# A change to a kernel

A Trainium2 kernel in raw Bass. Each change is traced through the code before it is run; then its result is given, and at the end why.

## The inputs

From the reference program:

~~~python
D_MODEL = 1024
BATCH = 1
SEQ = 512
DEPTH = 2
N_MIXERS = 2
N_A_LAYERS = (DEPTH + 1) // 2
N_B_LAYERS = DEPTH // 2
GDN_HEADS = 8
GDN_DK = 128
GDN_DV = 128
GDN_CONV = 4
GDN_CHUNK = 64
GDN_HK = GDN_HEADS * GDN_DK
GDN_HV = GDN_HEADS * GDN_DV
GDN_IN = 2 * GDN_HK + 2 * GDN_HV + 2 * GDN_HEADS
GDN_CONV_CH = 2 * GDN_HK + GDN_HV
DSW_GROUPS = ((128, 1), (512, 4), (2048, 16))
DSW_N_GROUPS = len(DSW_GROUPS)
DSW_HEADS = 8
DSW_DH = 64
DSW_HG = DSW_HEADS * DSW_DH
DSW_IN = 3 * DSW_N_GROUPS * DSW_HG
REL_BUCKETS = 32
REL_MAX_DIST = 2048
REL_HEADS = DSW_N_GROUPS * DSW_HEADS
FFN_HIDDEN = -(-8 * D_MODEL // (3 * 256)) * 256
RMS_EPS = 1e-6
HEAD_DIM = 64
ROPE_THETA = 10000.0
NORM_EPS = 1e-6
NEG = -1e30
BRANCH_W = D_MODEL // 2
N_BRANCH = 4
NSA_HEADS = BRANCH_W // HEAD_DIM
NSA_KV = 2
NSA_R = NSA_HEADS // NSA_KV
CMP_LEN = 32
CMP_STRIDE = 16
CMP_HIDDEN = 256
SEL_LEN = 64
SEL_TOPK = 16
NSA_WINDOW = 512
SEL_Q_CHUNK = 32
FORCE_BONUS = 1e3
SWA_KV = 2
Q_BLOCK = 128
def setup_inputs(seed=0):
    out = dict(first_inputs(seed))
    for name, value in second_inputs(seed + 1).items():
        if name != "x":
            out[name + "_2"] = value
    return out
def setup_inputs(seed=0):
    import zlib
    import numpy as np
    out = dict(_drawn_inputs(seed))
    spreads = {}
    factors = {'norm_mix': 2.973,
     'gdn_out_norm': 4.472,
     'dsw_q_norm': 27.738,
     'dsw_k_norm': 21.986,
     'swa_sinks_2': 200.0,
     'conv_b_2': 200.0,
     'conv_ln_b_2': 200.0,
     'ffn_conv_b_2': 69.671,
     'norm_ffn': 6.61,
     'rel_bias': 3.225,
     'norm_mix_pre_2': 4.893,
     'norm_mix_post_2': 28.946,
     'norm_ffn_pre_2': 13.969,
     'norm_ffn_post_2': 28.574,
     'nsa_cmp_pos_2': 60.165,
     'conv_ln_g_2': 64.0,
     'pool_scale_2': 11.294,
     'nsa_cmp_w1_2': 2.726}
    for name, (base, spread) in spreads.items():
        noise = np.random.default_rng([zlib.crc32(name.encode()), seed]).standard_normal(out[name].shape)
        drawn = base * np.exp(spread * noise) if base else spread * noise
        out[name] = jnp.asarray(drawn.astype(out[name].dtype))
    for name, factor in factors.items():
        out[name] = (out[name] * factor).astype(out[name].dtype)
    return out
~~~

## The kernel

This version passes the check below. Parts that the changes do not touch are left out, as marked.

~~~python
import math
from contextlib import ExitStack, contextmanager
import numpy as np
import concourse.bass as bass
from concourse import mybir
from concourse.alu_op_type import AluOpType as ALU
F32 = mybir.dt.float32
ACT = mybir.ActivationFunctionType
LOG_AND_EXP, GELU, SILU = 6, 11, 18
NEG_TOP = -3.0e38
AX = mybir.AxisListType
ds = bass.ds
P = 128
S = 512
D = 1024
KT = D // P
# ... lines 17 to 27 left out
WG, WH, WD = 3, 8, 64
# ... lines 29 to 104 left out
    def __init__(self, engine, sem, base=0):
        self.engine, self.sem, self.base, self.n = engine, sem, base, 0
# ... lines 107 to 124 left out
        self.slots = [sb(f"weight_slot{i}", [P, SLOT]) for i in range(2)]
# ... lines 126 to 137 left out
        self.ps = ctx.enter_context(nc.psum_tensor("psum", [P, 8, 512], F32))
# ... lines 139 to 149 left out
        bank, used = self.banks[self.turn], self.banks[1 - self.turn]
# ... lines 151 to 160 left out
def stream_weights(sp, c, steps, loads, loaded, done, first=0, ahead=0):
# ... lines 162 to 166 left out
def multiply_steps(pe, c, steps, dmas, loaded, done, freed, tiles, kt, weights, moving, ready=None, ready_from=0,
                   first=0, landed=0):
# ... lines 169 to 210 left out
        for part, c0, w in parts:
# ... lines 212 to 371 left out
        self.c, self.diagonal, self.gain, self.shift, self.bank = c, diagonal, gain, shift, bank
# ... lines 373 to 400 left out
        self.c, self.square, self.total, self.bank = c, square, total, bank
# ... lines 402 to 413 left out
        for j, part in enumerate(self.parts(pe)):
# ... lines 415 to 443 left out
        self.loaded, self.done, self.freed, self.before = loaded, done, freed, before
# ... lines 445 to 448 left out
    def sync(self, sp, ahead=0):
# ... lines 450 to 500 left out
class SevenProducts:
# ... lines 502 to 504 left out
    P1, P2, P6, P7, P4, P5, P3 = 0, 1, 2, 3, 4, 6, 7
# ... lines 506 to 513 left out
        self.loaded = sems[0:2]
        self.before = 0
        self.folded, self.half_done, self.done, self.combined, self.t_in, self.t_hidden, self.multiplied, self.link = sems[2:10]
# ... lines 517 to 528 left out
    def sync(self, sp, load_in, load_out, ahead=False):
# ... lines 530 to 549 left out
    def gpsimd(self, pool, whole=False, lead=False):
        c, nc = self.c, self.c.nc
        def fold(s, kc, before):
            b = lambda n: self.block(c.slots[s], n, kc)
            nc.gpsimd.tensor_tensor(b(self.S1), b(self.A21), b(self.A22), ALU.add).then_inc(self.folded, 1)
            pool.wait_ge(self.folded, before + 1)
            nc.gpsimd.tensor_tensor(b(self.S2), b(self.S1), b(self.A11), ALU.subtract).then_inc(self.folded, 1)
            pool.wait_ge(self.folded, before + 2)
            nc.gpsimd.tensor_tensor(b(self.S3), b(self.A11), b(self.A21), ALU.subtract).then_inc(self.folded, 1)
            pool.wait_ge(self.folded, before + 3)
            nc.gpsimd.tensor_tensor(b(self.S4), b(self.A12), b(self.S2), ALU.subtract).then_inc(self.folded, 1)
            pool.wait_ge(self.folded, before + 4)
# ... lines 562 to 619 left out
    def tensor(self, pe, ready, second_free=None, whole=False, lead=False):
        c, nc = self.c, self.c.nc
        late = whole or lead
        ORDER = ((self.P1, self.A11, "b11"), (self.P2, self.A12, "b21"), (self.P6, self.S2, "t2"), (self.P7, self.S3, "t3"),
                 (self.P4, self.A22, "t4"), (self.P5, self.S1, "t1"), (self.P3, self.S4, "b22"))
        def products(s, bank, hidden, k0, kc, begin, end, folds, first=False):
            for r, b, name in ORDER:
                if r == self.P6:
                    pe.wait_ge(self.folded, folds)
                if first and r in (self.P6, self.P7, self.P4):
                    pe.wait_ge(self.t_in, {self.P6: 2, self.P7: 4 if late else 3, self.P4: 3 if late else 4}[r])
# ... lines 631 to 711 left out
    def combine(self, dve, n, bank, half, full, c1, c2):
# ... lines 713 to 726 left out
        nc.vector.tensor_tensor(u2, u4, p(self.P6), ALU.add).then_inc(self.link, 1)
        dve.wait_ge(self.link, n * 4 + 2)
        nc.vector.tensor_tensor(u3, u2, p(self.P7), ALU.add).then_inc(self.link, 1)
# ... lines 730 to 732 left out
        nc.vector.tensor_tensor(u4, u2, p(self.P5), ALU.add).then_inc(self.link, 1)
# ... lines 734 to 821 left out
def swiglu(c, layer, ahead=None):
# ... lines 823 to 950 left out
def gdn_rows(c, layer, decay_rows, decay_cols, ring, w_ab, resets, scalars):
    nc = c.nc
    G, E, B = range(3)
    with c.stage(stacked=[P, S], work=[GH, 4, S], root=[P, S]) as (block, sems, stacked, work, root):
# ... lines 955 to 973 left out
        def _(pe):
# ... lines 975 to 981 left out
            last.then_inc(projected, 1)
# ... lines 983 to 995 left out
        def _(act):
# ... lines 997 to 1010 left out
            act.wait_ge(projected, 1)
# ... lines 1012 to 1019 left out
        def _(dve):
# ... lines 1021 to 1023 left out
            dve.wait_ge(projected, 1)
# ... lines 1025 to 1050 left out
class HeadProducts(SevenProducts):
    def __init__(self, c, sems):
        self.c = c
        self.loaded = sems[0:2]
        self.folded, self.half_done, self.done, self.combined, self.t_in, self.link = sems[2:8]
# ... lines 1056 to 1063 left out
    def fold(self, pool, n, pair):
        nc, b, at = self.c.nc, lambda j: self.block(self.c.slots[pair], j), n * 8 + 4 * pair
        nc.gpsimd.tensor_tensor(b(self.S1), b(self.A21), b(self.A22), ALU.add).then_inc(self.folded, 1)
        pool.wait_ge(self.folded, at + 1)
        nc.gpsimd.tensor_tensor(b(self.S2), b(self.S1), b(self.A11), ALU.subtract).then_inc(self.folded, 1)
        nc.gpsimd.tensor_tensor(b(self.S3), b(self.A11), b(self.A21), ALU.subtract).then_inc(self.folded, 1)
        pool.wait_ge(self.folded, at + 2)
        nc.gpsimd.tensor_tensor(b(self.S4), b(self.A12), b(self.S2), ALU.subtract).then_inc(self.folded, 1)
        pool.wait_ge(self.folded, at + 4)
# ... lines 1073 to 1080 left out
    def multiply(self, pe, n, pair, which, first=False):
        c, nc, at = self.c, self.c.nc, n * 8 + 4 * pair
        OPERANDS = {self.P1: (self.A11, "b11"), self.P2: (self.A12, "b21"), self.P6: (self.S2, "t2"), self.P7: (self.S3, "t3"),
                    self.P4: (self.A22, "t4"), self.P5: (self.S1, "t1"), self.P3: (self.S4, "b22")}
        for r in which:
# ... lines 1086 to 1093 left out
            if r == self.P5 and (not first or pair):
                pe.wait_ge(self.combined, at)
            if r in (self.P6, self.P7, self.P3):
                pe.wait_ge(self.folded, at + {self.P6: 2, self.P7: 3, self.P3: 4}[r])
            if first and not pair and r in (self.P6, self.P7, self.P4):
                pe.wait_ge(self.t_in, {self.P6: 2, self.P7: 3, self.P4: 4}[r])
            for k in range(KT // 2):
                last = nc.tensor.matmul(c.ps[:, r // 2, (r % 2) * self.HALF:(r % 2 + 1) * self.HALF],
                                        self.block(c.slots[pair], b)[:, k * P:(k + 1) * P], self.operand(False, name, k),
                                        start=(k == 0), stop=(k == KT // 2 - 1))
            if r == self.P4:
                last.then_inc(self.half_done, 1)
            if r == self.P3:
# ... lines 1107 to 1111 left out
    def combine_early(self, dve, n, pair, c1, c2):
# ... lines 1113 to 1119 left out
        nc.vector.tensor_tensor(u2, u4, p(self.P6), ALU.add).then_inc(self.link, 1)
        dve.wait_ge(self.link, at + 2)
        nc.vector.tensor_tensor(u3, u2, p(self.P7), ALU.add).then_inc(self.link, 1)
        dve.wait_ge(self.link, at + 3)
        self.put(c2, near, u3, p(self.P4))
    def combine_late(self, dve, n, pair, c1, c2):
# ... lines 1126 to 1129 left out
        nc.vector.tensor_tensor(u4, u2, p(self.P5), ALU.add).then_inc(self.link, 1)
        self.put(c2, far, u3, p(self.P5))
        dve.wait_ge(self.link, at + 4)
        self.put(c1, far, u4, p(self.P3))
def gdn_heads(c, st, decay_rows, decay_cols):
    nc = c.nc
    G, E, B = range(3)
    with c.stage(two_qkv=[P, 2, 3, S], root=[P, 2, S], picks=[BETA_ROWS.stop, 2, P], hot=[BETA_ROWS.stop, GH], chunkmask=[P, P]) as (
# ... lines 1138 to 1144 left out
        seven = HeadProducts(c, [sems[0], sems[1]] + sems[25:31])
        (P1, P2, P6, P7, P4, P5, P3) = (seven.P1, seven.P2, seven.P6, seven.P7, seven.P4, seven.P5, seven.P3)
# ... lines 1147 to 1160 left out
        def _(pe):
            def head(n, s, follow):
# ... lines 1163 to 1173 left out
                if follow:
                    seven.multiply(pe, n + 1, 0, (P6, P7, P4))
# ... lines 1176 to 1182 left out
                if follow:
                    seven.multiply(pe, n + 1, 0, (P5, P3))
# ... lines 1185 to 1195 left out
                if follow:
                    seven.multiply(pe, n + 1, 1, (P6, P7, P4, P5, P3))
# ... lines 1198 to 1206 left out
            for pair in range(2):
                seven.multiply(pe, 0, pair, (P1, P2, P6, P7, P4, P5, P3), first=True)
# ... lines 1209 to 1343 left out
def gdn_core(c, layer, st, tu, uu):
# ... lines 1345 to 1347 left out
    with c.stage(levels=[P, LEVELS, HC], masked=[P, 2, S], pairs=[P, 2, S], inner=[P, 2, S], scaled=[P, ADA_LATE, S],
                 stats=[P, 3, GH]) as (block, sems, levels, masked, pairs, inner, scaled, stats):
        normed, tile = scaled[:, 0:2, :], c.slots[1][:, :].rearrange("p (a k n) -> p a k n", a=2, k=KT // 2)
# ... lines 1351 to 1433 left out
        def _(pe):
# ... lines 1435 to 1577 left out
            with pe.Fori(0, KT // 2) as i:
                for s in range(2):
                    pe.wait_ge(out.loaded[s], i * 16 + 16)
                    pe.wait_ge(out.freed, i * 2 + (s + 1))
                    for k in range(GH):
                        if s == 0 and k % HALF == 0:
                            pe.wait_ge(gated, 2 * NCH - 1 + k // HALF)
                        last = nc.tensor.matmul(c.ps[:, 4 * s, :], out.tile(c.slots[s], GH)[:, k, :], og[:, k, :],
# ... lines 1586 to 1733 left out
def gated_deltanet(c, layer):
    nc = c.nc
    with ExitStack() as ctx:
# ... lines 1737 to 1748 left out
        gdn_core(c, layer, st, c.slots[0][:, :].rearrange("p (h a n) -> p h a n", h=GH, a=2), c.h[:, :, :])
# ... lines 1750 to 1755 left out
def window_part(c, engine, m, part, loaded):
    g, n, w = m // (WH // 2), m % (WH // 2), c.ins["dsw_w_in"][0, :, :]
    engine.dma_start(c.slots[m % 2][:, part * D:(part + 1) * D].rearrange("p (k n) -> p k n", k=KT),
                     columns(w, n * P + (part * WG + g) * WHG, P)).then_inc(loaded, 16)
class WindowProducts(SevenProducts):
# ... lines 1761 to 1779 left out
    def fold_early(self, pool, m):
        nc, b, at = self.c.nc, lambda j: self.block(self.c.slots[m % 2], j), 4 * (m - 1)
# ... lines 1782 to 1785 left out
    def fold_late(self, pool, m):
        nc, b, at = self.c.nc, lambda j: self.block(self.c.slots[m % 2], j), 4 * (m - 1)
# ... lines 1788 to 1791 left out
        bank, half = self.PLACE[r]
# ... lines 1793 to 1798 left out
    def multiply(self, pe, m, which):
        c, nc, at, g = self.c, self.c.nc, 4 * (m - 1), m // (WH // 2)
        OPERANDS = {self.P1: (self.A11, "b11"), self.P2: (self.A12, "b21"), self.P6: (self.S2, "t2"), self.P7: (self.S3, "t3"),
                    self.P4: (self.A22, "t4"), self.P5: (self.S1, "t1"), self.P3: (self.S4, "b22")}
        for r in which:
            b, name = OPERANDS[r]
            if r == self.P4:
                pe.wait_ge(self.combined, at + 1)
            if r == self.P3:
                pe.wait_ge(self.link, at + 3)
            if r in (self.P6, self.P7, self.P3):
                pe.wait_ge(self.folded, at + {self.P6: 2, self.P7: 3, self.P3: 4}[r])
            if r in (self.P6, self.P7, self.P4):
                sums = {self.P6: 2, self.P7: 3, self.P4: 4}[r]
# ... lines 1813 to 1816 left out
            for k in range(KT // 2):
                last = nc.tensor.matmul(self.product(r), self.block(c.slots[m % 2], b)[:, k * P:(k + 1) * P],
                                        self.moving(m, name, k), start=(k == 0), stop=(k == KT // 2 - 1))
            if r in (self.P1, self.P7, self.P5, self.P3):
                last.then_inc({self.P1: self.first_done, self.P7: self.half_done, self.P5: self.late_done, self.P3: self.done}[r], 1)
    def combine_early(self, dve, m, kept):
# ... lines 1823 to 1829 left out
        nc.vector.tensor_tensor(u2, u4, p(self.P6), ALU.add).then_inc(self.link, 1)
        dve.wait_ge(self.link, at + 2)
        nc.vector.tensor_tensor(u3, u2, p(self.P7), ALU.add).then_inc(self.link, 1)
    def combine_late(self, dve, m):
# ... lines 1834 to 1837 left out
        nc.vector.tensor_tensor(self.raw[:, 1, 0:self.HALF], u3, p(self.P4), ALU.add).then_inc(self.combined, 1)
        nc.vector.tensor_tensor(u4, u2, p(self.P5), ALU.add).then_inc(self.link, 1)
        nc.vector.tensor_tensor(self.raw[:, 1, self.HALF:S], u3, p(self.P5), ALU.add).then_inc(self.combined, 1)
        dve.wait_ge(self.link, at + 4)
        dve.wait_ge(self.done, m)
        nc.vector.tensor_tensor(self.raw[:, 0, self.HALF:S], u4, p(self.P3), ALU.add).then_inc(self.combined, 1)
def window_weights(c, engine, m, loaded):
    for part in (1, 0, 2):
# ... lines 1846 to 1849 left out
def window_attention(c, layer, scratch, biases, o_groups, neg_max, sums, tile):
    nc = c.nc
    NP = WH // 2
    NM, NR = WG * NP, WG * NP * TT
    with c.stage(square=[P, 2, S], root=[P, 2, 8], key_root=[P, S], q_two=[P, 2, S], k_two=[P, 2, S], v_rows=[P, 2, TT, P],
# ... lines 1855 to 1859 left out
        (w0, w1, projected, v_projected, squared, kept, summed, key_logged, logged, key_rooted, rooted, normed,
# ... lines 1861 to 1867 left out
        seven = WindowProducts(c, sems[38:47], h_of, work, qk_raw)
        (P1, P2, P6, P7, P4, P5, P3) = (seven.P1, seven.P2, seven.P6, seven.P7, seven.P4, seven.P5, seven.P3)
# ... lines 1870 to 1897 left out
        def _(sp):
# ... lines 1899 to 1915 left out
            for m in range(2, NM):
                if m == 2:
                    sp.wait_ge(projected, 2)
# ... lines 1919 to 1929 left out
        def _(pe):
            def weights(m, part, k):
                return c.slots[m % 2][:, (part * KT + k) * P:(part * KT + k + 1) * P]
            def project_keys(m, ks):
# ... lines 1934 to 1943 left out
                if ks[-1] == KT - 1:
                    last.then_inc(projected, 1)
            def project_queries(m):
                for k in range(KT):
                    last = nc.tensor.matmul(c.ps[:, Q, :], weights(m, Q, k), h_of[m // NP][:, k, :], start=(k == 0), stop=(k == KT - 1))
                last.then_inc(projected, 1)
# ... lines 1950 to 2035 left out
            seven.multiply(pe, 1, (P2, P6, P7, P4, P5, P3))
            for r in range(NR + 2):
                m, b = r // TT, r % TT
                if r < NR:
# ... lines 2040 to 2049 left out
                    if m + 2 < LAST:
                        if b == 0:
                            first_product(m + 2)
                        if b == 1:
                            seven.multiply(pe, m + 2, (P2, P6, P7))
                        if b == 2:
                            seven.multiply(pe, m + 2, (P4,))
                        if b == 3:
                            seven.multiply(pe, m + 2, (P5, P3))
# ... lines 2059 to 2064 left out
                if 1 <= r <= NR:
                    turn(r - 1)
        @block.scalar
        def _(act):
            def keep(m, part):
                if m in (0, LAST):
                    act.wait_ge(projected, 2 * (m == LAST) + part + 1)
# ... lines 2072 to 2125 left out
            for r in range(NR + 1):
                m, b = r // TT, r % TT
                if r < NR:
# ... lines 2129 to 2142 left out
        def _(dve):
# ... lines 2144 to 2198 left out
            for r in range(NR):
# ... lines 2200 to 2222 left out
def window_combine(c, o_groups, neg_max, sums, o):
    nc = c.nc
    WO = 8 * P
    with c.stage(order=[P, WO + 8], mine=[P, 2, TT, 2, WH, TT], weights=[P, WG, TT, WH], top=[P, TT, WH], total=[P, TT, WH],
                 wide=[P, 2, WG, TT, 2, 64], part=[P, 3, S]) as (block, sems, order, mine, weights, top, total, wide, part):
        (consts, masked, ordered, dve_link, differed, exped, weighed, widened, spread, scaled, added, pool_added, next_cleared, x_back) = sems[:14]
# ... lines 2229 to 2267 left out
        def _(act):
            act.wait_ge(differed, WG)
            nc.scalar.activation(weights[:, :, :, :], weights[:, :, :, :], ACT.Exp).then_inc(exped, 1)
            for pair in range(4):
                act.wait_ge(weighed, 1)
# ... lines 2273 to 2278 left out
        def _(dve):
# ... lines 2280 to 2305 left out
            nc.vector.tensor_tensor(flat, flat, total[:, :, :].rearrange("p b h -> p (b h)").unsqueeze(1).to_broadcast([P, WG, TT * WH]),
                                    ALU.mult).then_inc(weighed, 1)
# ... lines 2308 to 2320 left out
def first_out_weights(c, sp):
    for n in range(2):
        sp.dma_start(ProjectOut.tile(c.slots[n], WHG // P), out_weights(c, n)).then_inc(c.next_sems()[n], 16)
# ... lines 2324 to 2339 left out
def compressed_weights(c):
    return [slot[:, 3 * D:4 * D].rearrange("p (k n) -> p k n", k=KT) for slot in c.slots]
GROUPS = 2
QA0, QA1, KS, KW, VSW, KD, VD, QD0, QD1 = range(9)
NT = 9
STEPS = ((QA0, QA1), (KS, KW), (VSW, KD, VD), (QD0, QD1))
# ... lines 2346 to 2349 left out
DMAS = [sum(2 if t in HALVES else 1 for t in step) for step in STEPS]
LOAD0, LOAD1, KC_LOADED = 0, 1, 43
CONV_SUMS = slice(21, 26)
def attend_step(c, engine, layer, g, j, tiles, halves, wide, loaded):
    for i, t in enumerate(tiles):
        i = PLACE.get(t, i)
        tile = c.slots[j % 2][:, i * D:(i + 1) * D].rearrange("p (k n) -> p k n", k=KT)
# ... lines 2357 to 2362 left out
def first_attend_weights(c, sp, layer, done):
# ... lines 2364 to 2369 left out
    attend_step(c, sp, layer, 0, 0, STEPS[0], HALVES, WIDE, sems[LOAD0])
class AttendProducts(SevenProducts):
# ... lines 2372 to 2375 left out
        self.first_done, self.half_done, self.combined, self.h_summed, self.link, self.folded = sems
# ... lines 2377 to 2387 left out
    def fold_early(self, pool, q, slot):
        nc, b, at = self.c.nc, lambda j: self.block(self.c.slots[slot], j), 4 * q
# ... lines 2390 to 2393 left out
    def fold_late(self, pool, q, slot):
        nc, b, at = self.c.nc, lambda j: self.block(self.c.slots[slot], j), 4 * q
# ... lines 2396 to 2405 left out
    def multiply(self, pe, q, slot, far_free):
        c, nc, at = self.c, self.c.nc, 4 * q
        ORDER = ((self.P1, self.A11, "b11"), (self.P2, self.A12, "b21"), (self.P6, self.S2, "t2"), (self.P7, self.S3, "t3"),
                 (self.P4, self.A22, "t4"), (self.P5, self.S1, "t1"), (self.P3, self.S4, "b22"))
        if q:
            pe.wait_ge(self.combined, at)
        for r, b, name in ORDER:
            if r in (self.P6, self.P7, self.P3):
                pe.wait_ge(self.folded, at + {self.P6: 2, self.P7: 3, self.P3: 4}[r])
            if q == 0 and r in (self.P6, self.P7, self.P4):
                pe.wait_ge(self.h_summed, {self.P6: 2, self.P7: 3, self.P4: 4}[r])
            if r == self.P4 and far_free is not None:
                pe.wait_ge(*far_free)
            for k in range(KT // 2):
                last = nc.tensor.matmul(self.product(r), self.block(c.slots[slot], b)[:, k * P:(k + 1) * P], self.moving(name, k),
# ... lines 2421 to 2423 left out
            if r == self.P4:
                last.then_inc(self.half_done, 1)
        return last
    def combine_pair(self, dve, q, done, count, t):
# ... lines 2428 to 2434 left out
        nc.vector.tensor_tensor(u2, u4, p(self.P6), ALU.add).then_inc(self.link, 1)
        dve.wait_ge(self.link, at + 2)
        nc.vector.tensor_tensor(u3, u2, p(self.P7), ALU.add).then_inc(self.link, 1)
        dve.wait_ge(self.link, at + 3)
        nc.vector.tensor_tensor(c2[:, near], u3, p(self.P4), ALU.add).then_inc(self.combined, 1)
        dve.wait_ge(done, count)
        nc.vector.tensor_tensor(u4, u2, p(self.P5), ALU.add).then_inc(self.link, 1)
        nc.vector.tensor_tensor(c2[:, far], u3, p(self.P5), ALU.add).then_inc(self.combined, 1)
        dve.wait_ge(self.link, at + 4)
        nc.vector.tensor_tensor(c1[:, far], u4, p(self.P3), ALU.add).then_inc(self.combined, 1)
def attend(c, layer, gates, w1, o_nsa, o_swa, sums_in):
    nc, w_in = c.nc, c.ins["w_in_2"]
    BANK_OF = {QA0: 4, QA1: 5, KS: 0, KW: 1, VSW: 3, KD: 6, VD: 7, QD0: 6, QD1: 7}
# ... lines 2448 to 2455 left out
    NR, NSWA = len(rounds), TT
    RING = 3
    assert NR % RING == 2
# ... lines 2459 to 2475 left out
    with c.stage(w2=[P, 2, 2, 64], rope=[P, 2, S], band=[P, 2 * P], causal=[P, S],
                 cmpadd=[P, TT * NCMP], cmpmul=[P, TT * NCMP], sinks=[P, DEPTH * 8], minus_sinks=[P, DEPTH * 8],
                 raw=[P, NT, S], turned_q=[P, 7, S], cross=[P, 2, S], blocks=[P, CMP_LEN, 64], fold=[P, 64],
                 hidden=[P, 2, CMP_HID], hidden_t=[P, 2, 2, GROUPS * NCMP], k_all=[P, GROUPS * NCMP],
                 v_all=[NCMP, GROUPS, 64], k_cmp=[P, NCMP], v_cmp=[NCMP, 64], v_rows=[P, 2, TT, P],
                 probs=[P, RING, 2, S], probs_t=[P, 2, 2, TT, P], stats=[P, 4, RING, 2, TT], gate_w=[P, KT, 32],
                 gate_fold=[P, 24], work=[P, 3, S // 2], relay=[P, 8]) as (
            block, sems, w2, rope, band, causal, cmpadd, cmpmul, sinks, minus_sinks, raw, roped, cross, blocks, fold,
            hidden, hidden_t, k_all, v_all, k_cmp, v_cmp, v_rows, probs, probs_t, stats, gate_w, gate_fold, work, relay):
        (w0_loaded, w1_loaded, consts, projected, copied, crossed, turned_with_cos, rotated, v_turned, v_ready,
         blocks_ready, hid_done, hid_ready, cmp_done, cmp_ready, scored, masked, topped, maxed, exped, sink_ready,
         summed, inverse_ready, weighed, turned, turned_copied, attended, o_copied, sink_negated, whole_seen,
# ... lines 2488 to 2492 left out
        loaded = (w0_loaded, w1_loaded)
        seven = AttendProducts(c, sems[52:58], sums_in, work, raw)
        kc_weights = compressed_weights(c)
        after = c.next_sems()
        ahead = SevenSteps(c, after[CONV_SUMS], (after[LOAD0], after[LOAD1]), None, sums_in, None)
        assert (w0_loaded.num, w1_loaded.num, kc_loaded.num) == tuple(sems[i].num for i in (LOAD0, LOAD1, KC_LOADED))
        CONSTS = 16 * 9
        SWAP = 16 * 4
        FIRST = (16 * DMAS[0], 16 * DMAS[1])
        ROUND = (16 * (DMAS[0] + DMAS[2]), 16 * (DMAS[1] + DMAS[3]))
        @block.sync
        def _(sp):
            def load(g, j):
                sp.wait_ge(projected, g * 4 + (j + 1))
                attend_step(c, sp, layer, g, j, STEPS[j], HALVES, WIDE, loaded[j % 2])
            def swap_halves(g, j):
                for i, t in enumerate(ROPED):
                    if t not in STEPS[j]:
# ... lines 2511 to 2531 left out
            for g in range(GROUPS):
                for j in range(4):
                    if j < 2:
                        load(g, j + 2)
                    elif g + 1 < GROUPS:
                        load(g + 1, j - 2)
                    swap_halves(g, j)
            first_conv_weights(c, sp, layer, projected, GROUPS * 4 + 1)
        @block.gpsimd
        def _(pool):
            nc.gpsimd.memset(gate_w[:, :, :], 0.0).then_inc(fold_ready, 1)
            pool.wait_ge(fold_ready, 1)
            nc.gpsimd.memset(blocks[:, :, GROUPS * NCMP:64], 0.0).then_inc(fold_ready, 1)
            pool.wait_ge(fold_ready, 2)
            nc.gpsimd.tensor_copy(fold[0:64, :], c.ident[0:64, 0:64]).then_inc(fold_ready, 1)
            pool.wait_ge(fold_ready, 3)
            nc.gpsimd.tensor_copy(fold[64:P, :], c.ident[64:P, 64:P]).then_inc(fold_ready, 1)
# ... lines 2549 to 2552 left out
            for g in range(GROUPS):
                if g == 0:
                    pool.wait_ge(kc_done, GROUPS)
                    pool.wait_ge(loaded[1], FIRST[1])
                    seven.fold_early(pool, 0, 1)
                else:
                    pool.wait_ge(weighed, g * NR)
                    pool.wait_ge(loaded[1], g * ROUND[1] + FIRST[1])
                    seven.fold_early(pool, 2 * g, 1)
                for i, t in enumerate(ROPED):
                    n = g * 7 + i
                    if t == KS:
                        seven.fold_late(pool, 2 * g, 1)
                        pool.wait_ge(loaded[0], (g + 1) * ROUND[0])
                        seven.fold_early(pool, 2 * g + 1, 0)
                    if t == KD:
                        seven.fold_late(pool, 2 * g + 1, 0)
                    pool.wait_ge(copied, g * NT + (t + 1))
                    if n >= 2:
                        pool.wait_ge(rotated, n - 1)
                    nc.gpsimd.tensor_tensor(cross[:, n % 2, :], raw[:, t, :], rope[:, 0, :], ALU.mult).then_inc(turned_with_cos, 1)
            pool.wait_ge(weighed, GROUPS * NR)
            ahead.fold(pool, 0)
        @block.tensor
        def _(pe):
            pe.sem_inc(projected, 2)
            pe.sem_inc(turned, RING)
            pe.sem_inc(attended, 2)
            n = GROUPS * NCMP
            def project(g, j, tiles=None):
                if tiles is None or tiles[0] == STEPS[j][0]:
                    pe.wait_ge(loaded[j % 2], g * ROUND[j % 2] + (FIRST[j % 2] if j < 2 else ROUND[j % 2]))
                if j == 2:
                    pe.wait_ge(gates_ready, 1)
                    pe.wait_ge(hid_ready, 1)
                    pe.wait_ge(o_copied, g * 4 + 1)
                for t in STEPS[j] if tiles is None else tiles:
                    i = PLACE.get(t, STEPS[j].index(t))
                    if t in (KS, KD):
                        last = seven.multiply(pe, 2 * g + (t == KD), j % 2, (copied, g * NT + QA1 + 1) if t == KS else None)
                        continue
                    if t in (KW, VD):
                        continue
                    for k in range(KT):
                        last = nc.tensor.matmul(c.ps[:, BANK_OF[t], :], c.slots[j % 2][:, (i * KT + k) * P:(i * KT + k + 1) * P],
                                                c.h[:, k, :], start=(k == 0), stop=(k == KT - 1))
                if t == STEPS[j][-1]:
                    last.then_inc(projected, 1)
            def turn_values(g):
                for i, t in enumerate((VSW, VD)):
                    pe.wait_ge(copied, g * NT + (t + 1))
                    for tt in range(TT):
                        last = nc.tensor.transpose(c.ps[:, 4 + i, tt * P:(tt + 1) * P], raw[:, t, tt * P:(tt + 1) * P], c.ident[:, :])
                    last.then_inc(v_turned, 1)
            def gate_products():
                pe.wait_ge(gate_w_loaded, 16)
                for k in range(KT):
                    part = slice(32 * (k % 4), 32 * (k % 4) + 32)
# ... lines 2611 to 2630 left out
            def fold_hidden():
                pe.wait_ge(hid_ready, 1)
                for j in range(4):
                    last = nc.tensor.matmul(c.ps[:, 2, j * n:(j + 1) * n], hidden[:, j // 2, (j % 2) * P:(j % 2 + 1) * P],
                                            fold[:, 0:n], start=True, stop=True)
                last.then_inc(hid_turned, 1)
            def compressed_keys():
# ... lines 2638 to 2642 left out
                for g in range(GROUPS):
# ... lines 2644 to 2650 left out
            for g in range(GROUPS):
# ... lines 2652 to 2656 left out
            project(0, 0)
            turn_gates()
            compress()
            for g in range(GROUPS):
                project(g, 1)
                if g == 0:
                    pe.wait_ge(parts_copied, 1)
                    fold_hidden()
                    project(g, 2, (VSW,))
                    compressed_keys()
                    project(g, 2, (KD, VD))
                else:
                    project(g, 2)
                pe.wait_ge(cmp_ready, g + 1)
                for t in range(NR + 3):
                    if t < NR:
# ... lines 2673 to 2682 left out
                        pe.wait_ge(turned_copied, g * NR + (t + 1))
# ... lines 2684 to 2698 left out
                    if t == 0:
                        project(g, 3, (QD0,))
                        turn_values(g)
                    if t == 1:
                        project(g, 3, (QD1,))
                    if 2 <= t <= NR + 1:
                        u = t - 2
                        w, tiles = rounds[u]
                        pe.wait_ge(weighed, g * NR + (u + 1))
# ... lines 2708 to 2714 left out
                    if t >= 3:
# ... lines 2716 to 2718 left out
                        pe.wait_ge(turned_copied, g * NR + (u + 1 + RING))
# ... lines 2720 to 2731 left out
                        else:
                            for i, (br, pr, qt) in enumerate(tiles):
                                for j in range(nk):
                                    v_at = 64 if br == WIN else 0
                                    for a in range(2):
                                        last = nc.tensor.matmul(c.ps[64 * a:64 * a + 64, 6 + pr, qt * P:(qt + 1) * P],
                                                                v_rows[:, br == SWA, first_key_tile(br, qt) + j, v_at:v_at + 64],
                                                                probs_t[:, u % 2, a, i * nk + j, :],
                                                                start=(j == 0 and br == SWA),
                                                                stop=(j == nk - 1 and (br == SWA or (br, qt) == (WIN, TT - 1))))
                        last.then_inc(attended, 1)
                    if g + 1 < GROUPS and t in (NR, NR + 1):
                        project(g + 1, 0, STEPS[0][t - NR:t - NR + 1])
        @block.scalar
        def _(act):
            def const(dst, src):
                act.dma_start(dst, src).then_inc(consts, 16)
            const(rope[:, 0, :], c.const("cos"))
            const(rope[:, 1, :], c.const("sin"))
            const(band[:, :], c.const("band"))
            const(cmpadd[:, :], c.const("cmpadd"))
            const(cmpmul[:, :], c.const("cmpmul"))
# ... lines 2754 to 2763 left out
            for g in range(GROUPS):
# ... lines 2765 to 2769 left out
            def copy_projected(g, j):
                act.wait_ge(projected, g * 4 + (j + 3))
                for t in STEPS[j]:
# ... lines 2773 to 2778 left out
                    nc.scalar.activation(raw[:, t, :], c.ps[:, BANK_OF[t], :], ACT.Copy,
# ... lines 2780 to 2788 left out
            nc.scalar.activation(hidden_t[:, :, :, :].rearrange("p a b n -> p (a b n)"), c.ps[:, 2, 0:4 * GROUPS * NCMP],
                                 ACT.Gelu_apprx_tanh).then_inc(hid_back, 1)
            load_table(nc, act, LOG_AND_EXP)
            for g in range(GROUPS):
# ... lines 2793 to 2797 left out
                for t in range(NR + 2):
                    if t >= 2:
# ... lines 2800 to 2802 left out
                        act.wait_ge(turned, g * NR + (u + 1 + RING))
                        act.wait_ge(attended, g * NR + (u + 1))
# ... lines 2805 to 2807 left out
                    if t == NSA_ROUNDS + 2:
                        act.wait_ge(attended, g * NR + (NSA_ROUNDS + 2))
                        copy_sums(o_nsa)
                    if t < NR:
                        w, tiles = rounds[t]
                        act.wait_ge(maxed, g * NR + (t + 1))
                        act.wait_ge(turned, g * NR + (t + 1))
# ... lines 2815 to 2831 left out
                act.wait_ge(attended, g * NR + (NR + 2))
                copy_sums(o_swa)
        @block.vector
        def _(dve):
# ... lines 2836 to 2840 left out
            dve.wait_ge(kc_copied, GROUPS)
            line = raw[:, 0, :]
            strided = bass.AP(tensor=line.tensor, offset=line.offset,
                              ap=[list(line.ap[0]), [1, CMP_LEN], [S, GROUPS], [CMP_STRIDE, NCMP]])
            nc.vector.tensor_tensor(blocks[:, :, 0:GROUPS * NCMP].rearrange("p l (g n) -> p l g n", g=GROUPS), strided,
                                    c.vec[:, ds(layer * CMP_LEN + pos_at, CMP_LEN)].unsqueeze(2).unsqueeze(3)
                                    .to_broadcast([P, CMP_LEN, GROUPS, NCMP]), ALU.add).then_inc(blocks_ready, 1)
            dve.wait_ge(hid_done, 1)
            seven.sum_h(dve)
            seven.combine_pair(dve, 0, projected, 4, KS)
            dve.wait_ge(cmp_done, 1)
            nc.vector.tensor_copy(k_all[:, :], c.ps[:, 2, 0:GROUPS * NCMP])
            nc.vector.tensor_copy(v_all[:, :, :].rearrange("p g n -> p (g n)"), c.ps[0:NCMP, 2, P:2 * P]).then_inc(all_ready, 1)
            dve.wait_ge(all_ready, 1)
            for g in range(GROUPS):
# ... lines 2856 to 2866 left out
                if g:
                    seven.combine_pair(dve, 2 * g, projected, g * 4 + 4, KS)
                rotate(0)
                rotate(1)
                seven.combine_pair(dve, 2 * g + 1, projected, g * 4 + 5, KD)
# ... lines 2872 to 2876 left out
                for t in range(NR + 1):
                    if t in (1, 4, 5):
                        rotate({1: 4, 4: 5, 5: 6}[t])
                    if g == GROUPS - 1 and t == 13:
                        dve.sem_inc(ahead.t_in, 4)
                    if t < NR:
# ... lines 2883 to 2892 left out
                        dve.wait_ge(scored, g * NR + (t + 1))
# ... lines 2894 to 2911 left out
                    if t >= 1:
# ... lines 2913 to 2916 left out
                        dve.wait_ge(exped, g * NR + (u + 1))
# ... lines 2918 to 2922 left out
                        dve.wait_ge(inverse_ready, g * NR + (u + 1))
# ... lines 2924 to 2943 left out
                        ins.then_inc(weighed, 1)
class SevenSteps(SevenProducts):
    def __init__(self, c, sems, loaded, done, sums_in, work):
        self.c, self.loaded, self.done, self.sums_in, self.work = c, loaded, done, sums_in, work
        self.folded, self.half_done, self.combined, self.t_in, self.link = sems
# ... lines 2949 to 2972 left out
    def fold(self, pool, n):
        nc = self.c.nc
        b = lambda j: self.block(self.c.slots[n % 2], j)
        pool.wait_ge(self.loaded[n % 2], 32 * (n // 2 + 1))
        nc.gpsimd.tensor_tensor(b(self.S1), b(self.A21), b(self.A22), ALU.add).then_inc(self.folded, 1)
        pool.wait_ge(self.folded, 4 * n + 1)
        nc.gpsimd.tensor_tensor(b(self.S2), b(self.S1), b(self.A11), ALU.subtract).then_inc(self.folded, 1)
        pool.wait_ge(self.folded, 4 * n + 2)
        nc.gpsimd.tensor_tensor(b(self.S3), b(self.A11), b(self.A21), ALU.subtract).then_inc(self.folded, 1)
        pool.wait_ge(self.folded, 4 * n + 3)
        nc.gpsimd.tensor_tensor(b(self.S4), b(self.A12), b(self.S2), ALU.subtract).then_inc(self.folded, 1)
        pool.wait_ge(self.folded, 4 * n + 4)
    def multiply(self, pe, n):
        c, nc = self.c, self.c.nc
        ORDER = ((self.P1, self.A11, "b11"), (self.P2, self.A12, "b21"), (self.P6, self.S2, "t2"), (self.P7, self.S3, "t3"),
                 (self.P4, self.A22, "t4"), (self.P5, self.S1, "t1"), (self.P3, self.S4, "b22"))
        s = n % 2
        pe.wait_ge(self.loaded[s], 32 * (n // 2 + 1))
        if n >= 2:
            pe.wait_ge(self.combined, 4 * n - 4)
        for r, b, name in ORDER:
            if r == self.P6:
                pe.wait_ge(self.folded, 4 * n + 4)
            if n == 0 and r in (self.P6, self.P7, self.P4):
                pe.wait_ge(self.t_in, {self.P6: 2, self.P7: 3, self.P4: 4}[r])
            for k in range(KT // 2):
                last = nc.tensor.matmul(c.ps[:, 4 * s + r // 2, (r % 2) * self.HALF:(r % 2 + 1) * self.HALF],
                                        c.slots[s][:, b * 512 + k * P:b * 512 + (k + 1) * P], self.operand(name, k),
                                        start=(k == 0), stop=(k == KT // 2 - 1))
            if r == self.P2:
                last.then_inc(self.first_done, 1)
            if r == self.P4:
                last.then_inc(self.half_done, 1)
        last.then_inc(self.done, 1)
    def combine_step(self, dve, n, c1, c2):
        if n:
            dve.wait_ge(self.combined, 4 * n)
        self.combine(dve, n, n % 2, n + 1, n + 3, c1, c2)
def first_conv_weights(c, sp, layer, done, before):
    for s in range(2):
        sp.wait_ge(done, before + s)
        for t in range(2):
            sp.dma_start(c.slots[s][:, t * D:(t + 1) * D].rearrange("p (k n) -> p k n", k=KT),
                         layer_columns(c.ins["w_in_2"], layer, s * P + IN_B + t * BW, P)).then_inc(c.next_sems()[(LOAD0, LOAD1)[s]], 16)
def conv_pool_gates(c, layer, o_conv, o_pool, gates, sums_in, early):
    nc, w_in, w_gate = c.nc, c.ins["w_in_2"], c.ins["w_gate_2"]
    CT = BW // P
    PAD, PPAD = CONVW - 1, POOLW[-1] - 1
    GLU, POOL, SEVEN, STEPS = CT, CT // 2, 20, 22
    FIRST_GATE = GLU + POOL
    with c.stage(padded=[P, CT, PAD + S], windows=[P, 2, PPAD + S], poolinv=[P, 64],
# ... lines 3024 to 3027 left out
        pooled_in = o_pool
        (load0, load1, consts, done, freed, zeroed, squashed, glued, tapped, pool_link, pooled,
         mix_loaded, mean_done, centred, squared, var_done, rooted, inverted, normed, mixed, mix_copied) = sems[:21]
        loaded = (load0, load1)
        seven = SevenSteps(c, sems[CONV_SUMS], loaded, done, sums_in, work)
        seven.first_done, seven.first_copied = sems[27:29]
        ahead = BranchProducts(c, c.next_sems(), early, None)
        @block.gpsimd
        def _(pool):
            nc.gpsimd.memset(padded[:, :, 0:PAD], 0.0).then_inc(zeroed, 1)
            nc.gpsimd.memset(pool_in[:, :, 0:PPAD], 0.0).then_inc(zeroed, 1)
            nc.gpsimd.memset(windows[:, :, :], 0.0).then_inc(zeroed, 1)
            pool.wait_ge(zeroed, 3)
            link = Links(pool, pool_link)
            last = {}
            def add_windows(j):
                src, span, turn = pool_in[:, j, :], 1, 0
                while span < POOLW[j]:
# ... lines 3046 to 3055 left out
            for n in range(SEVEN):
                if n:
                    seven.fold(pool, n)
# ... lines 3059 to 3068 left out
            for n in range(2):
                ahead.fold(pool, n)
        @block.sync
        def _(sp):
# ... lines 3073 to 3075 left out
            def tile(s, t):
                return c.slots[s][:, t * D:(t + 1) * D].rearrange("p (k n) -> p k n", k=KT)
# ... lines 3078 to 3090 left out
            sp.wait_ge(done, STEPS + 1)
# ... lines 3092 to 3094 left out
        def _(pe):
            def whole(n, t):
# ... lines 3097 to 3100 left out
                for k in range(KT):
                    last = nc.tensor.matmul(c.ps[:, 4 * s + t, :], c.slots[s][:, (t * KT + k) * P:(t * KT + k + 1) * P],
# ... lines 3103 to 3214 left out
class AddNormed:
    POOL = 4
# ... lines 3217 to 3439 left out
class LateTail(HalfTail):
    N, BANK, POOL = KT // 2 - 1, 5, 4
# ... lines 3442 to 3458 left out
        nc.scalar.activation(self.z(n), y, ACT.Copy, scale=self.post(n)).then_inc(self.late_kept, 1)
# ... lines 3460 to 3481 left out
BRANCHES = (0, 3, 2, 1)
EARLY = BRANCHES[0:2]
class BranchProducts(SevenSteps):
    KB = BW // 2
    BUFFERS = 4
    STEPS = KT // 2 * len(BRANCHES)
    def __init__(self, c, sems, operands, work):
        self.c, self.operands, self.work = c, operands, work
        self.loaded = (sems[LOAD0], sems[LOAD1]) + tuple(sems[30:32])
        self.folded, self.half_done, self.done, self.combined, self.link, self.first_done, self.first_copied = sems[32:39]
        self.summed = sems[39:43]
    def buffer(self, n):
        m = n % self.BUFFERS
        at = (1 - m % 2) * (SLOT // 2)
        return self.c.slots[m // 2][:, at:at + SLOT // 2]
# ... lines 3497 to 3505 left out
    def fold(self, pool, n):
        nc = self.c.nc
        b = lambda j: self.block(n, j)
        pool.wait_ge(self.loaded[n % self.BUFFERS], 32 * (n // self.BUFFERS + 1))
        nc.gpsimd.tensor_tensor(b(self.S1), b(self.A21), b(self.A22), ALU.add).then_inc(self.folded, 1)
        pool.wait_ge(self.folded, 4 * n + 1)
        nc.gpsimd.tensor_tensor(b(self.S2), b(self.S1), b(self.A11), ALU.subtract).then_inc(self.folded, 1)
        pool.wait_ge(self.folded, 4 * n + 2)
        nc.gpsimd.tensor_tensor(b(self.S3), b(self.A11), b(self.A21), ALU.subtract).then_inc(self.folded, 1)
        pool.wait_ge(self.folded, 4 * n + 3)
        nc.gpsimd.tensor_tensor(b(self.S4), b(self.A12), b(self.S2), ALU.subtract).then_inc(self.folded, 1)
        pool.wait_ge(self.folded, 4 * n + 4)
# ... lines 3518 to 3537 left out
    def multiply(self, pe, n):
        c, nc, b = self.c, self.c.nc, BRANCHES[n % len(BRANCHES)]
        ORDER = ((self.P1, self.A11, "b11"), (self.P2, self.A12, "b21"), (self.P6, self.S2, "t2"), (self.P7, self.S3, "t3"),
                 (self.P4, self.A22, "t4"), (self.P5, self.S1, "t1"), (self.P3, self.S4, "b22"))
# ... lines 3542 to 3544 left out
        for r, weights, name in ORDER:
            if r == self.P6:
# ... lines 3547 to 3555 left out
            if r == self.P4:
# ... lines 3557 to 3562 left out
def out_tile(c, n):
    at = (2 * D if n < KT // 2 else 0) + n % 2 * D
    return c.slots[n // 2 % 2][:, at:at + D].rearrange("p (k n) -> p k n", k=KT)
def merge_branches(c, layer, operands, gates, late_room):
    nc = c.nc
    NB, HS = len(BRANCHES), S // 2
    LATE, FIRST = range(KT // 2, KT), range(KT // 2)
    ORDER = tuple((0, n) for n in range(KT)) + tuple((1, n) for n in LATE) + tuple((1, n) for n in FIRST)
    with c.stage(square=[P, 2, 3, HS], total=[P, 3, HS], diagonal=[P, 2, HS], work=[P, 3, HS], made=[P, 2, 2, S]) as (
# ... lines 3572 to 3575 left out
        seven = BranchProducts(c, sems, operands, work)
        STEPS = seven.STEPS
# ... lines 3578 to 3586 left out
        def half(of, j):
            q, n = ORDER[j]
            return of[:, n, q * HS:(q + 1) * HS]
        @block.gpsimd
        def _(pool):
# ... lines 3592 to 3602 left out
            seven.fold(pool, 2)
            seven.sum_inputs(pool, nc.gpsimd, BRANCHES[2])
            seven.fold(pool, 3)
            for n in range(1, STEPS):
                add_branch(n - 1)
                if n + 3 < STEPS:
                    seven.fold(pool, n + 3)
            tail.add_pool(pool, range(KT))
        @block.scalar
        def _(act):
            c.nc.scalar.activation(c.small[:, 5, 0:1], c.eps[:, :], ACT.Sqrt)
            for n in range(STEPS):
                seven.copy_first(act, n)
            def keep(j):
                act.wait_ge(done, 2 + KT + j + 1)
                nc.scalar.activation(half(c.h, j), y(j), ACT.Copy, scale=post(ORDER[j][1])).then_inc(kept, 1)
# ... lines 3619 to 3631 left out
        def _(sp):
            for n in range(2, STEPS):
# ... lines 3634 to 3636 left out
            for buffer, q in enumerate((0, 2, 1, 3)):
                sp.wait_ge(seven.done, STEPS - seven.BUFFERS + buffer + 1)
# ... lines 3639 to 3647 left out
        def _(pe):
            pe.sem_inc(done, 2 + KT)
            for n in range(STEPS):
                seven.multiply(pe, n)
            def product(j, ks):
                q, n = ORDER[j]
# ... lines 3654 to 3665 left out
            READY = tuple(k for k in range(KT) if k not in LAST_MADE)
            pe.wait_ge(out_loaded[0], 32)
            pe.wait_ge(seven.combined, 4 * (STEPS - 1))
# ... lines 3669 to 3685 left out
        def _(dve):
            seven.sum_inputs(dve, nc.vector, BRANCHES[3])
            for n in range(STEPS):
# ... lines 3689 to 3696 left out
            dve.wait_ge(added, 2 * (STEPS - 1 - (STEPS - 1) // NB - 1))
            for g in range(2):
                sum_ = gates[:, KT // 2 - 1 + g * (KT // 2), :]
                dve.wait_ge(gated, 2 * STEPS - 1 + g)
                nc.vector.tensor_tensor(sum_, sum_, made[:, (STEPS - 1) % 2, g, :], ALU.add).then_inc(freed, 1)
            def add_tile(j):
                q, s = ORDER[j][0], j % 2
# ... lines 3704 to 3804 left out
        late, ahead = self.late_tiles(), len(self.X_BANKS)
# ... lines 3806 to 3939 left out
def second_block(c):
    nc = c.nc
    for layer in range(DEPTH):
        with ExitStack() as ctx:
# ... lines 3944 to 3957 left out
            operands = tuple(zip((o_nsa, o_conv, o_pool, o_swa), sums))
# ... lines 3959 to 3983 left out
~~~

## The check

Each version is built for the chip and then run in the instruction-level simulator with its race detector on. The run must end, and the outputs must be finite and agree with the reference within bounds. A version can fail by a data race, a semaphore race, a deadlock, NaN or inf, wrong values, a read of memory that it has not written, or a refusal by the build. The simulator fills memory that was never written with NaN and refuses most reads of bytes that still belong to an earlier tile.

## Change 1, to the kernel above

~~~diff
--- before.py
+++ after.py
@@ -2598,6 +2598,16 @@
                                                 c.h[:, k, :], start=(k == 0), stop=(k == KT - 1))
                 if t == STEPS[j][-1]:
                     last.then_inc(projected, 1)
+            QUERY_PARTS = (0, 1, 2, 3, 4, KT, 2 * KT)
+            def next_queries(g, part):
+                if part == 0:
+                    pe.wait_ge(loaded[0], g * ROUND[0] + FIRST[0])
+                for j in range(*QUERY_PARTS[part:part + 2]):
+                    i, k = j // KT, j % KT
+                    last = nc.tensor.matmul(c.ps[:, BANK_OF[STEPS[0][i]], :], c.slots[0][:, j * P:(j + 1) * P],
+                                            c.h[:, k, :], start=(k == 0), stop=(k == KT - 1))
+                if part == len(QUERY_PARTS) - 2:
+                    last.then_inc(projected, 1)
             def turn_values(g):
                 for i, t in enumerate((VSW, VD)):
                     pe.wait_ge(copied, g * NT + (t + 1))
@@ -2740,8 +2750,8 @@
                                                                 start=(j == 0 and br == SWA),
                                                                 stop=(j == nk - 1 and (br == SWA or (br, qt) == (WIN, TT - 1))))
                         last.then_inc(attended, 1)
-                    if g + 1 < GROUPS and t in (NR, NR + 1):
-                        project(g + 1, 0, STEPS[0][t - NR:t - NR + 1])
+                    if g + 1 < GROUPS and NR - 4 <= t <= NR + 1:
+                        next_queries(g + 1, t - (NR - 4))
         @block.scalar
         def _(act):
             def const(dst, src):
~~~

### Trace

**Step 1. The hunks.**
- Hunk 1 adds `QUERY_PARTS = (0, 1, 2, 3, 4, KT, 2 * KT)` and `next_queries(g, part)`. It waits on `loaded[0]`, reads `c.slots[0]` and `c.h`, writes the banks of `STEPS[0]` (QA0 bank 4, QA1 bank 5), and increments `projected` on the last part.
- Hunk 2 replaces `project(g + 1, 0, ...)` at t = NR and NR+1 by `next_queries(g + 1, t - (NR - 4))` at t = NR-4 .. NR+1.

**Step 2. Indices.** With KT = 8, part 0 is `range(0, 1)`: i = 0, k = 0, bank 4, `start=True`. Parts 1, 2 and 3 each do one matmul, k = 1, 2, 3. Part 4 is `range(4, 8)`, which stops bank 4. Part 5 is `range(8, 16)`: i = 1, k = 0..7, bank 5. Six parts fit t = NR-4 .. NR+1. The old weight column was `(i * KT + k) * P`, and `j = i * KT + k` gives the same one. `PLACE` is in a left-out line. If it moved QA0 or QA1 within the slot, the new indexing would differ; no printed line decides that.

**Step 3. `projected`.** Does the count change? The old split incremented only when `t == STEPS[j][-1]`, that is on QA1 at NR+1. The new code increments at `part == len(QUERY_PARTS) - 2`, which is 5, also at NR+1. The number and the place are the same.

**Step 4. Weights, now needed four rounds earlier.** Only g = 0 makes the call (`g + 1 < GROUPS`), so the wait is `loaded[0] >= ROUND[0] + FIRST[0]`, the value `project(1, 0)` used. Can the load be stuck behind something this loop must do first? `load(1, 0)` waits `projected >= 5`. The preload is 2, and steps 0, 1, 2 of group 0 bring it to 5 before the round loop. On the sync queue the load stands after `swap_halves(0, 0)` and `swap_halves(0, 1)`, whose tiles come from steps already projected. The sync queue reaches it ahead of `swap_halves(0, 2)`. No cycle appears in the printed lines. Slot 0 is free too: at 5, step 2's products have read it.

**Step 5. `c.h`.** It was read in this stage by the same matmuls before. Nothing printed writes it during the rounds.

**Step 6. Who owns bank 4 between NR-4 and NR?** The exact score and transpose destinations are in left-out lines, so the layout must come from what is printed. `RING = 3`, `probs=[P, RING, 2, S]`: each round has two halves of 512 fp32, so two banks, and three rounds need six banks. Banks 6 and 7 hold the attention outputs (`c.ps[64 * a:64 * a + 64, 6 + pr, ...]`), leaving exactly banks 0..5. The score of round t, under `if t < NR`, waits `turned_copied >= g * NR + (t + 1)`, while the attend of round u waits `g * NR + (u + 1 + RING)` for its own copy. So round t waits until the transposes of round t-3 have been copied out. That is the wait of a PSUM ring in which a round's transposes occupy the banks of its scores: round r in banks 2(r % 3) and 2(r % 3) + 1.

**Step 7. Test of that reading.** `assert NR % RING == 2` fits it. NR-1 has residue 1 (banks 2, 3), NR-2 residue 0 (banks 0, 1), NR-3 residue 2 (banks 4, 5). The pair 4, 5 is then the first released at the tail, just where QA0 and QA1 went at t = NR and NR+1. `turn_values` at t = 0 also uses 4 and 5, before round 2 needs them.

**Step 8. The old place, t = NR.** The attend has u = NR-3 and waits `turned_copied >= NR - 2 + RING`, the copy of round NR-3 out of banks 4, 5. Then `project` writes bank 4. No later round scores there. Ordered.

**Step 9. The new place, t = NR-4.** By hand on the tensor queue:
- Scores of round NR-4 go to banks 2, 3 and wait for the copy of NR-7.
- Transposes of u = NR-6 follow, after `weighed`. NR-6 has residue 2: banks 4, 5.
- Attend of u = NR-7 waits only for the copy of NR-7.
- Part 0 waits `loaded[0]` and writes all of bank 4.

Does anything order part 0 behind the copy of NR-6 out of bank 4? That copy gives `turned_copied` the value NR-5+RING. The highest value awaited so far is NR-6+RING, one short. The `loaded[0]` wait concerns DMA only and was satisfiable long before. The copying engine waits for `turned`, so its read follows the transposes, but nothing links it to part 0. The engines are separate processors ordered only by semaphores. The Trainium skill's PSUM page adds that a TensorE write and another engine's read in one bank and quadrant at once is a collision, with no arbitration by the hardware. This is an unordered write against a read.

**Step 10. The next trips.** At t = NR-3 the scores of that round go to banks 4, 5 after the copy of NR-6, and overwrite part 0's partial sum. Part 1 then writes the k = 1 product with `start=False` into bank 4 while VectorE reads the round's scores after `scored`: a second race. At t = NR-2 part 2 writes again beside the softmax reads. At t = NR-1 the transposes of NR-3 overwrite the bank, part 3 lands on them, and part 4 at t = NR finishes a QA0 that lacks early terms. The values would be wrong as well.

**Step 11. Part 5.** Bank 5 is written at NR+1, after the NR-3 copy was awaited at NR. It closes as in the old code.

**Step 12. Weighing.** Indices, counts and loads hold. The fault is bank 4 being used four rounds before its ring slot retires. Wrong values in QA0 follow too, but the unordered access at t = NR-4 is met first and on every schedule. What stays uncertain is the left-out bank expression, inferred here from the waits, the ring size and the assertion. The forecast is a data race on PSUM bank 4.

Verdict before the run: it fails with a data race (chance of passing: 9 in 100).

### Result

The version failed with a data race.

~~~text
PsumBankConflict: PSUM bank conflict (core 0): Activation READ(psum) and the earlier PE WRITE(psum) both use PSUM bank 4, partitions 0-31, and nothing orders them: the earlier instruction is PE instruction #5750 and engine Activation is only synchronized with PE instructions through #5741.
Prior Instruction I-11886 :  PE Matmult wait:S[bank0_0]>=160 out=[dt.float32@psum_set+2048:[[4096, 128], [1, 512]]] in=[dt.float32@h_normed_set:[[4096, 128], [1, 512]], dt.float32@weight_slot0_set:[[4096, 128], [1, 128]]] start_tensor_calc=True stop_tensor_calc=False tile_size=(128, 128) tile_position=(0, 0) 
Current Instruction I-12683 : ACT Activation wait:S[bank0_26]>=12 out=[dt.float32@probs_t_11104_set+1024:[[2048, 128], [1, 1024]]] in=[dt.float32@psum_set+2048:[[4096, 128], [1, 1024]], 0, 1, 0] func=ActivationFunctionType.Copy  update:S[bank0_25]++1
~~~

## Why change 1 failed

Another version passed the same check. Against the failing version (the hunks that bear on the fault; 4 others are left out):

~~~diff
--- before.py
+++ after.py
@@ -2597,16 +2595,6 @@
                         last = nc.tensor.matmul(c.ps[:, BANK_OF[t], :], c.slots[j % 2][:, (i * KT + k) * P:(i * KT + k + 1) * P],
                                                 c.h[:, k, :], start=(k == 0), stop=(k == KT - 1))
                 if t == STEPS[j][-1]:
-                    last.then_inc(projected, 1)
-            QUERY_PARTS = (0, 1, 2, 3, 4, KT, 2 * KT)
-            def next_queries(g, part):
-                if part == 0:
-                    pe.wait_ge(loaded[0], g * ROUND[0] + FIRST[0])
-                for j in range(*QUERY_PARTS[part:part + 2]):
-                    i, k = j // KT, j % KT
-                    last = nc.tensor.matmul(c.ps[:, BANK_OF[STEPS[0][i]], :], c.slots[0][:, j * P:(j + 1) * P],
-                                            c.h[:, k, :], start=(k == 0), stop=(k == KT - 1))
-                if part == len(QUERY_PARTS) - 2:
                     last.then_inc(projected, 1)
             def turn_values(g):
                 for i, t in enumerate((VSW, VD)):
@@ -2750,8 +2738,8 @@
                                                                 start=(j == 0 and br == SWA),
                                                                 stop=(j == nk - 1 and (br == SWA or (br, qt) == (WIN, TT - 1))))
                         last.then_inc(attended, 1)
-                    if g + 1 < GROUPS and NR - 4 <= t <= NR + 1:
-                        next_queries(g + 1, t - (NR - 4))
+                    if g + 1 < GROUPS and t in (NR, NR + 1):
+                        project(g + 1, 0, STEPS[0][t - NR:t - NR + 1])
         @block.scalar
         def _(act):
             def const(dst, src):
~~~

The cause is `next_queries(g + 1, t - (NR - 4))`, which starts QA0 (`BANK_OF` 4) while bank 4 still belongs to the attention ring.

The PE write carries `wait:S[bank0_0]>=160`, which is `loaded[0]`, with start true and stop false: part 0. Counting the semaphore names, `bank0_25` is `turned_copied` and `bank0_26` is `attended`. The ACT read is the transpose copy waiting `attended` 12, so u = 11. It takes 1024 columns from psum+2048, banks 4 and 5.

Part 0 follows those transposes on PE, so it likely runs at t = 13 = NR-4, giving NR = 17. PE has then awaited `turned_copied` only up to 14, the copy of round 10; round 11's copy makes it 15. ACT is ordered through #5741, likely the last transpose of round 11. The write is #5750. Neither of these two accesses waits for the other.

Restoring `t in (NR, NR + 1)` and `project` cures this: by t = 17 the attend of round 14 has awaited 18.

A chip would be harmed. The skill's PSUM page says a TensorE write and ScalarE read meeting in one bank and quadrant is a collision without arbitration. Part 0 can also destroy transposes not yet copied. Not run.

The trace in hindsight. Step 9 decided it: with NR = 17 its unordered copy, round NR-6, is round 11, and its `NR-5+RING` against `NR-6+RING` is 15 against 14. Steps 6, 7 and 9 took the bank ring and the `turned_copied` preset from waits, since those lines are left out. The message settles that round 11's transposes lie in banks 4 and 5, read by ACT. Step 10's later faults, bank 4 overwritten by round 14's scores and QA0 losing early terms, were not run; the passing version has neither, because QA0 is again one unbroken project at t = NR. Step 2's doubt about `PLACE` stays open.

To carry over. When matmuls move to earlier rounds of a software pipeline, find which ring slot owns their PSUM bank in each new round, and compare the highest copy-out count already awaited on TensorE with the count that frees the bank; a wait for the weights does not cover it.
